# A change to a kernel

A Trainium2 kernel in Tile. Each change is traced through the code before it is run; then its result is given, and at the end why.

## The inputs

From the reference program:

~~~python
D_MODEL = 1024
BATCH = 1
SEQ = 512
DEPTH = 2
GRID_W = 64
CTX_LEN = 256
HEAD_DIM = 64
GROUP_WIDTH = D_MODEL // 4
MIX_WIDTH = 4 * GROUP_WIDTH
S5_WIDTH = GROUP_WIDTH
S5_CH = 16
S5_GROUPS = S5_WIDTH // S5_CH
S5_STATE = 64
NA_HEADS = GROUP_WIDTH // HEAD_DIM
NA_KR = 8
NA_KC = 16
GQA_Q_HEADS = GROUP_WIDTH // HEAD_DIM
GQA_KV_HEADS = max(GQA_Q_HEADS // 2, 1)
GQA_GROUP = GQA_Q_HEADS // GQA_KV_HEADS
GQA_BLOCK = 128
LRU_WIDTH = GROUP_WIDTH
LRU_BLOCKS = GROUP_WIDTH // HEAD_DIM
LRU_BLOCK_DIM = LRU_WIDTH // LRU_BLOCKS
LRU_CONV = 4
LRU_C = 8.0
D_FF = ((8 * D_MODEL // 3 + 127) // 128) * 128
FFN_RES = 0.5
ROPE_BASE = 10000.0
EPS = 1e-6
N_MOD = 9
IN_SPLITS = (S5_WIDTH,
             NA_HEADS * HEAD_DIM, NA_HEADS * HEAD_DIM, NA_HEADS * HEAD_DIM,
             GQA_Q_HEADS * HEAD_DIM, GQA_KV_HEADS * HEAD_DIM, GQA_KV_HEADS * HEAD_DIM,
             LRU_WIDTH, LRU_WIDTH)
IN_COLS = sum(IN_SPLITS)
~~~

The reference program's inputs, by name, type and shape:

~~~text
x: float32 [1, 512, 1024]
c: float32 [1, 1024]
ctx: float32 [1, 256, 1024]
c_ctx: float32 [1024]
w_ada: float32 [2, 1024, 9216]
b_ada: float32 [2, 9216]
g_ffn1: float32 [2, 1024]
w_ffn1_in: float32 [2, 1024, 5632]
w_ffn1_out: float32 [2, 2816, 1024]
g_mix: float32 [2, 1024]
w_in: float32 [2, 1024, 2048]
w_out: float32 [2, 1024, 1024]
s5_lambda_re: float32 [2, 2, 16, 64]
s5_lambda_im: float32 [2, 2, 16, 64]
s5_log_step: float32 [2, 2, 16]
s5_b_re: float32 [2, 2, 16, 64, 16]
s5_b_im: float32 [2, 2, 16, 64, 16]
s5_c_re: float32 [2, 2, 16, 16, 64]
s5_c_im: float32 [2, 2, 16, 16, 64]
s5_d: float32 [2, 256]
s5_w_glu: float32 [2, 256, 256]
na_rpb: float32 [2, 4, 15, 31]
gqa_q_norm: float32 [2, 64]
gqa_k_norm: float32 [2, 64]
lru_conv_w: float32 [2, 4, 256]
lru_conv_b: float32 [2, 256]
lru_w_a: float32 [2, 2, 4, 64, 64]
lru_b_a: float32 [2, 2, 256]
lru_w_x: float32 [2, 2, 4, 64, 64]
lru_b_x: float32 [2, 2, 256]
lru_lambda: float32 [2, 2, 256]
g_ffn2: float32 [2, 1024]
w_ffn2_in: float32 [2, 1024, 5632]
w_ffn2_out: float32 [2, 2816, 1024]
g_final: float32 [1024]
~~~

## The kernel

This version passes the check below. Parts that the changes do not touch are left out, as marked.

~~~python
import math
from contextlib import ExitStack, contextmanager
import numpy as np
import concourse.bass as bass
import concourse.tile as tile
from concourse import mybir
from concourse._compat import with_exitstack
F32 = mybir.dt.float32
F32R = mybir.dt.float32r
AF = mybir.ActivationFunctionType
ALU = mybir.AluOpType
P = 128
D = 1024
NT = D // P
TL = 512
TC = 256
TT = TL + TC
DFF = 2816
NFF = DFF // P
EPS = 1e-6
SLOTS = {"e": 8, "l": 12, "z": 5, "g": 16}
LOG2E = 1.0 / math.log(2.0)
LN2_1 = 0.693359375
LN2_2 = math.log(2.0) - LN2_1
ROUND = 12582912.0
FF = (5, 5, 4, 4, 4)
FINAL_AT = 2
SUMS_AT = 1
class Net:
    def __init__(self, ctx, tc, A, out):
# ... lines 31 to 33 left out
        self.const = ent(tc.tile_pool(name="const", bufs=1))
        self.small = ent(tc.tile_pool(name="small", bufs=4))
        self.wraw = ent(tc.tile_pool(name="wraw", bufs=3))
        self.wb = ent(tc.tile_pool(name="wb", bufs=2))
        self.psb = ent(tc.tile_pool(name="psb", bufs=2, space=bass.MemoryType.PSUM))
        self.psm = ent(tc.tile_pool(name="psm", bufs=2, space=bass.MemoryType.PSUM))
        self.pool = ent(tc.tile_pool(name="p", bufs=1))
        self.dram = ent(tc.tile_pool(name="dram", bufs=1, space=bass.MemoryType.DRAM))
        self.uid = 0
    def t(self, tag, dt=F32):
        return self.pool.tile([P, TT + 2], dt, name=self.nm(tag), tag=tag, bufs=SLOTS[tag])
    def bank(self, name, tag="psm"):
        return self.psm.tile([P, 512], F32, name=self.nm(name), tag=tag)
    def nm(self, s):
        self.uid += 1
        return f"{s}_{self.uid}"
    def setup(self):
        nc, c = self.nc, self.const
        self.ident = c.tile([P, P], F32, name="ident")
        nc.gpsimd.dma_start(self.ident, self.A["k_ident"])
        self.ones = c.tile([P, 1], F32, name="ones")
        nc.vector.memset(self.ones, 1.0)
        self.zero = c.tile([P, 1], F32, name="zero")
        nc.vector.memset(self.zero, 0.0)
        self.R = c.tile([P, TT], F32, name="R")
        self.ssq = c.tile([P, TT], F32, name="ssq")
        self.mods = [c.tile([P, 72, 2], F32, name=f"mods{l}") for l in range(2)]
        self.cols = [c.tile([P, P], F32, name=f"cols{l}") for l in range(3)]
        self.cos, self.sin = (c.tile([P, TL], F32, name=x) for x in ("cos", "sin"))
        self.perm = c.tile([P, P], F32, name="perm")
        self.bones = c.tile([P, 2], F32, name="bones")
# ... lines 65 to 99 left out
    def load_rpb(self):
        nc = self.nc
        m = 2 * 4 * 15 * 31
        self.rpb = self.dram.tile([m + 128], F32, name="rpb")
        z = self.const.tile([1, 64], F32, name="zrow")
        nc.vector.memset(z, 0.0)
        nc.sync.dma_start(self.rpb[0:64].unsqueeze(0), z)
        nc.sync.dma_start(self.rpb[64 + m:128 + m].unsqueeze(0), z)
        nc.sync.dma_start(self.rpb[64:64 + m].unsqueeze(0), self.A["na_rpb"].rearrange("l h a b -> (l h a b)").unsqueeze(0))
    ROWS = (("b_ada", 72), ("g_ffn1", 8), ("g_mix", 8), ("g_ffn2", 8), ("lru_conv_w", 8),
            ("lru_conv_b", 2), ("lru_b_a", 4), ("lru_b_x", 4), ("lru_lambda", 4))
    FIRST, REST = ROWS[:2], ROWS[2:]
    def load_vectors(self, l, names=None):
        nc, A = self.nc, self.A
        pk = self.small.tile([P, TT], F32, name=self.nm("pack"), tag="sq", bufs=2)[:, :P]
# ... lines 115 to 136 left out
        if l == 2:
            self.s2 = self.const.tile([P, NT, 2], F32, name="s2")
            for i in range(2):
                nc.scalar.activation(self.s2[:, :, i], self.cols[2][:, 8 * i:8 * i + 8], AF.Silu)
    def col(self, l, name, i=0, n=1):
        o = self.row0[name] + i
        return self.cols[l][:, o:o + n]
    def load_rows(self, t, b):
        raw = self.t("g")
        src = self.A["x"][0, t * P:(t + 1) * P, :] if t < 4 else self.A["ctx"][0, (t - 4) * P:(t - 3) * P, :]
        self.nc.sync.dma_start(raw[:, :512], src[:, b * 512:(b + 1) * 512])
        return raw
    def transpose_rows(self, raws):
        nc = self.nc
        self.h = []
        for j in range(NT):
            ps = self.psb.tile([P, 1024], F32, name=self.nm("px"), tag="psb")
            for t in range(6):
                o = (j % 4) * P
                nc.tensor.transpose(ps[:, t * P:(t + 1) * P], raws[j // 4][t][:, o:o + P], self.ident)
            h = self.t("e")
            (nc.vector.tensor_copy if j % 2 else nc.scalar.copy)(h[:, :TT], ps[:, :TT])
            self.h.append(h)
            self.sq_tile(j, TT, nc.vector)
    def park(self):
        self.hd = self.dram.tile([NT, P, TT], F32, name=self.nm("hd"))
        for j in range(NT):
            self.nc.sync.dma_start(self.hd[j], self.h[j][:, :TT])
    def unpark(self, j, nt):
        self.h[j] = self.t("e")
        self.nc.sync.dma_start(self.h[j][:, :nt], self.hd[j, :, :nt])
# ... lines 168 to 187 left out
        def done():
            ps, arow = st["ps"], self.t("z")[:, :512]
            nc.vector.memset(arow, 0.0)
            for q in range(groups):
                nc.scalar.copy(arow[32 * q:32 * q + 2, :], ps[32 * q:32 * q + 2, :])
            pt = self.bank("pt", "pst")
            for b in range(4):
                nc.tensor.transpose(pt[:, b * P:(b + 1) * P], arow[:, b * P:(b + 1) * P], self.ident)
            src = pt.rearrange("p (b q g r) -> p g q b r", b=4, g=kg, q=4 // kg)[:, :, :2, :, 0:2]
            self.ada_add(0, 4 * q0, [src[:, g] for g in range(kg)])
        return [lambda part=None, k=k: rows(k, part) for k in range(0, NT, 2)]
    def ada_add(self, l, c, parts):
        n = parts[0].shape[1] * parts[0].shape[2]
        out = self.mods[l][:, c:c + n, :].rearrange("p (q b) r -> p q b r", b=parts[0].shape[2])
        bias = self.col(l, "b_ada", c, n).rearrange("p (q b) -> p q b", b=parts[0].shape[2]).unsqueeze(3).to_broadcast(list(out.shape))
        for i, x in enumerate(parts):
            self.nc.vector.tensor_tensor(out, x, out if i else bias, ALU.add)
    def ada_steps(self, l, qs, ring=None):
        parts = [x for q in qs for x in self.ada_group(l, q, ring)]
        steps = []
        for i in range(0, len(parts), 3):
            first, second, _ = parts[i:i + 3]
            steps += [lambda f=first, d=parts[i - 1] if i else None: (d and d(), f()), second]
        return steps[:-1] + [lambda f=steps[-1], d=parts[-1]: (f(), d())]
    def ada_group(self, l, q, ring):
        nc = self.nc
        acc = []
        def rows(k0):
            raw = (ring() if ring else self.wraw).tile([P, 4, 512], F32, name=self.nm("wa"), tag="wraw")
            nc.sync.dma_start(raw, self.A["w_ada"][l, k0 * P:(k0 + 4) * P, q * 512:(q + 1) * 512].rearrange("(k p) c -> p k c", p=P))
            for k in range(4):
                for r in range(2):
                    s = self.s2[:, k0 + k, r:r + 1]
                    if k0 + k == 0:
                        if r and q % 2:
                            acc.append(self.ssq[:, :512])
                        elif r:
                            acc.append(self.accs.tile([P, 512], F32, name=self.nm("acc"), tag="acc"))
                        else:
                            acc.append(self.small.tile([P, TT], F32, name=self.nm("acc"), tag="sq", bufs=2)[:, :512])
# ... lines 228 to 230 left out
        def done():
            ps, arow = self.bank("pa")[:, :256], self.t("z")[:, :256]
            for i in range(4):
                nc.tensor.matmul(ps[32 * i:32 * i + 32], lhsT=self.ones.to_broadcast([P, 32]), rhs=acc[i // 2][:, i % 2 * 256:i % 2 * 256 + 256],
                                 start=True, stop=True)
            nc.scalar.copy(arow, ps)
            pt = self.bank("pt", "pst")[:, :256]
            for b in range(2):
                nc.tensor.transpose(pt[:, b * P:(b + 1) * P], arow[:, b * P:(b + 1) * P], self.ident)
            self.ada_add(l, 4 * q, [pt.rearrange("p (b r h x) -> p h b r x", b=2, r=2, h=2)[:, :, :, :, 0]])
        return [lambda: rows(0), lambda: rows(4), done]
    def gain_scale(self, l, gname, mi):
        gs = self.small.tile([P, NT, 2], F32, name=self.nm("gs"), tag="gs", bufs=2)
        g = self.col(l, gname, 0, 8).unsqueeze(2).to_broadcast([P, NT, 2])
        self.nc.vector.scalar_tensor_tensor(gs, self.mods[l][:, 8 * mi:8 * mi + 8, :], 1.0, g, ALU.add, ALU.mult)
        return gs
    def gate(self, l, mi, f):
        gt = self.small.tile([P, NT, 2], F32, name=self.nm("gt"), tag="gt", bufs=2)
        self.nc.vector.tensor_scalar_mul(gt, self.mods[l][:, 8 * mi:8 * mi + 8, :], f)
        return gt
    def segs(self, nt):
        return ((0, TL, 0),) if nt == TL else ((0, TL, 0), (TL, TT, 1))
    def hg_shift(self, j, l, mi):
        h, lo = self.hg[j]
        sh = self.mods[l][:, 8 * mi + j, :]
        self.nc.scalar.copy(h[:, 0:2], sh)
        self.nc.vector.tensor_sub(lo[:, 0:2], sh, h[:, 0:2].bitcast(F32))
    def hg_tile(self, j, l, mi, gs, nt):
# ... lines 259 to 271 left out
    def sq_tile(self, j, nt, eng=None):
        nc = self.nc
        if j == 0:
            nc.scalar.square(self.ssq[:, :nt], self.h[j][:, :nt])
        else:
            sq = self.small.tile([P, TT], F32, name=self.nm("sq"), tag="sq", bufs=2)
            nc.scalar.square(sq[:, :nt], self.h[j][:, :nt])
            (eng or nc.gpsimd).tensor_add(self.ssq[:, :nt], self.ssq[:, :nt], sq[:, :nt])
    def exp_small(self, pool, out, x):
        V, sh = self.nc.vector, list(out.shape)
        k, r, p = (pool.tile(sh, F32, name=self.nm(t), tag=t + str(sh[1]), bufs=1) for t in ("ex_k", "ex_r", "ex_p"))
        i = pool.tile(sh, mybir.dt.int32, name=self.nm("ex_i"), tag="ex_i" + str(sh[1]), bufs=1)
# ... lines 284 to 295 left out
    def rsqrt(self, r, src, scale):
        V, sh = self.nc.vector, list(r.shape)
        w, k = int(np.prod(sh[1:])), len(sh)
        v, t = (self.small.tile([P, 36 if k == 3 else 8], F32, name=self.nm(x), tag=x + str(k), bufs=1 if k == 3 else 2)[:, :w] for x in ("rs_v", "rs_t"))
# ... lines 300 to 309 left out
    def rms_factor(self, nt):
# ... lines 311 to 313 left out
        for i in range(n):
            nc.tensor.matmul(ps[:, i:i + 1], lhsT=self.ssq[:, i * P:(i + 1) * P], rhs=self.ones, start=True, stop=True)
        r = self.small.tile([P, 8], F32, name=self.nm("r6"), tag="r6")
        self.rsqrt(r[:, :n], ps[:, :n], 1.0 / D)
        for b in range(0, n, 4):
            m = min(4, n - b)
            pb = self.bank("pb", "pst")
            for i in range(m):
                nc.tensor.matmul(pb[:, i * P:(i + 1) * P], lhsT=r[:, b + i:b + i + 1].to_broadcast([P, P]), rhs=self.ident,
                                 start=True, stop=True)
            nc.scalar.copy(self.R[:, b * P:(b + m) * P], pb[:, :m * P])
    def wload(self, src, k0, kn, c0, cn=256, pool=None):
        raw = (pool or self.wraw).tile([P, kn, cn], F32, name=self.nm("wr"), tag="wraw")
        self.nc.sync.dma_start(raw, src[k0 * P:(k0 + kn) * P, c0:c0 + cn].rearrange("(k p) c -> p k c", p=P))
        return raw
    def wsplit(self, raw, kn, o):
        nc = self.nc
        hi = self.wb.tile([P, 8, P], F32R, name=self.nm("wh"), tag="wh")
        lo = self.wb.tile([P, 8, P], F32R, name=self.nm("wl"), tag="wl")
        nc.scalar.copy(hi[:, :kn], raw[:, :, o:o + P])
        nc.vector.tensor_sub(lo[:, :kn], raw[:, :, o:o + P], hi[:, :kn].bitcast(F32))
        return hi, lo
    def mm(self, chunks, w, xs, kn):
        nc = self.nc
        hi, lo = w
        for k in range(kn):
            xh, xl = xs(k)
            for i, (wt, xt) in enumerate(((hi, xl), (lo, xh), (hi, xh))):
                for dst, (a, b) in chunks:
                    nc.tensor.matmul(dst, lhsT=wt[:, k, :], rhs=xt[:, a:b], start=(k == 0 and i == 0),
                                     stop=(k == kn - 1 and i == 2))
    def hgx(self, k):
        return self.hg[k]
    def in_tile(self, w, nt):
        ps = self.psb.tile([P, 1024], F32, name=self.nm("pi"), tag="psb")
        self.mm(self.in_chunks(ps, nt), w, self.hgx, NT)
        return ps
    def in_chunks(self, ps, nt):
        return (ps[:, 254:512], (0, 258)), (ps[:, 512:256 + nt], (258, nt + 2))
    def in_pair(self, wa, wb, nt, late):
        ps = [self.psb.tile([P, 1024], F32, name=self.nm("pi"), tag="psb") for _ in range(2)]
        for i in (1, 0):
            for p, w in zip(ps, (wa, wb)):
                self.mm(self.in_chunks(p, nt)[i:i + 1], w, self.hgx, NT)
            if i:
                late()
        return ps
    def ffn(self, l, w_in, w_out, gate, nt, finish, hooks=(), late=None, ring=None):
# ... lines 362 to 364 left out
        def pair(f):
            if f >= NFF:
                return
            raws[f] = (self.wload(w_in, 0, NT, f * P), self.wload(w_in, 0, NT, DFF + f * P))
        def ff_in(f):
# ... lines 370 to 373 left out
            if late and f == 0:
                pa, pb = self.in_pair(self.wsplit(ra, NT, o), self.wsplit(rb, NT, o), nt, late)
                parts = ((0, nt, pb[:, 256:256 + nt]),)
            else:
                pa = self.in_tile(self.wsplit(ra, NT, o), nt)
                if f == 0:
                    pb, pc = self.bank("pi"), self.bank("pi")
                    self.mm(((pb[:, 254:512], (0, 258)), (pc[:, :nt - 256], (258, nt + 2))), self.wsplit(rb, NT, o), self.hgx, NT)
                    parts = ((0, 256, pb[:, 256:512]), (256, nt, pc[:, :nt - 256]))
                else:
                    pb = self.in_tile(self.wsplit(rb, NT, o), nt)
                    parts = ((0, nt, pb[:, 256:256 + nt]),)
            bc = self.small.tile([P, 2], F32, name=self.nm("bc"), tag="bc")
            ta = self.t("z")
# ... lines 388 to 394 left out
            for a, b, i in self.segs(nt):
                nc.vector.scalar_tensor_tensor(tb[:, a:b], tb[:, a:b], pb[:, 254 + i:255 + i], ta[:, a:b], ALU.add, ALU.mult)
            uh = self.t("l", F32R)
            ul = self.t("l", F32R)
            nc.scalar.copy(uh[:, :nt], tb[:, :nt])
            nc.gpsimd.tensor_sub(ul[:, :nt], tb[:, :nt], uh[:, :nt].bitcast(F32))
            return uh, ul
        u = {0: ff_in(0)}
        f0 = 0
        for gi, fn in enumerate(FF):
# ... lines 405 to 417 left out
            for j in range(NT):
# ... lines 419 to 421 left out
                ps = self.psb.tile([P, 1024], F32, name=self.nm("po"), tag="psb")
# ... lines 423 to 431 left out
    def residual(self, j, ps, gate, nt):
        for a, b, i in self.segs(nt):
            self.nc.vector.scalar_tensor_tensor(self.h[j][:, a:b], ps[:, a:b], gate[:, j, i:i + 1], self.h[j][:, a:b],
                                                ALU.mult, ALU.add)
    def last_group(self, w_out, f0, fn, raw, ring, u, gate):
        self.tok = [[self.t("g")[:, :512] for _ in range(2)] for _ in range(4)]
        ws = []
        H = TL // 2
# ... lines 440 to 443 left out
        for hf in range(2):
            c = slice(hf * H, hf * H + H)
            for j in range(NT):
                ps = self.bank("po")[:, :H] if j % 2 else self.psb.tile([P, 1024], F32, name=self.nm("po"), tag="psb")[:, :H]
# ... lines 448 to 456 left out
    def split_kept(self, raw, kn, j):
        nc = self.nc
        o = j % 2 * P
        if j < 2 or j > 5:
            if o == 0:
                self.pair = [self.wb.tile([P, 8, P], F32R, name=self.nm(t), tag=t).rearrange("p a c -> p (a c)")[:, :kn * 256]
# ... lines 463 to 466 left out
        src = raw[:, :, o:o + P]
        nc.scalar.copy(hi, src)
        nc.vector.tensor_sub(lo, src, hi.bitcast(F32))
        return hi, lo
    def final_tile(self, j, hf, c):
        nc, end = self.nc, j == NT - 1
        sq = self.ssq[:, c]
        if j:
            sq = self.small.tile([P, TT], F32, name=self.nm("sq"), tag="sq", bufs=2)[:, c]
# ... lines 476 to 480 left out
        end = end and hf
# ... lines 482 to 488 left out
        for i in range(2):
            nc.tensor.transpose(ps[:, i * P:(i + 1) * P], hs[:, i * P:(i + 1) * P], self.ident)
        for i in range(2):
            (nc.scalar.copy if i or end or not hf else nc.vector.tensor_copy)(self.tok[2 * hf + i][j // 4][:, j % 4 * P:j % 4 * P + P],
                                                                    ps[:, i * P:(i + 1) * P])
    def sums(self, hf, c):
        nc = self.nc
        ps = self.bank("pr", "psm")
        for i in range(2):
            for k, t in enumerate((self.ssq[:, c], self.sq)[:hf + 1]):
                nc.tensor.matmul(ps[:, i:i + 1], lhsT=t[:, i * P:(i + 1) * P], rhs=self.ones, start=(k == 0), stop=(k == hf))
        self.r = self.small.tile([P, 8], F32, name=self.nm("r6"), tag="r6")
        self.rsqrt(self.r[:, :2], ps[:, :2], 1.0 / D)
    def final(self, hf):
        nc = self.nc
        for i in range(2):
            for b in range(2):
                t, o = self.tok[2 * hf + i][b], (2 * hf + i) * P
                if (i + b) % 2:
                    nc.scalar.activation(t, t, AF.Copy, scale=self.r[:, i:i + 1])
                else:
                    nc.vector.tensor_scalar_mul(t, t, self.r[:, i:i + 1])
                (nc.scalar if b and hf else nc.sync).dma_start(self.out[0, o:o + P, b * 512:(b + 1) * 512], t)
# ... lines 512 to 516 left out
AHEAD = 2000
GLU_AT = 8
UNITS = (3, 1)
SPLIT_AT = 3
MIX_AT = 2
FIRST_UNITS = 1
LAG = 0
LAGS = (0, 2, 3)
class Mixer:
    def __init__(self, net, l, need_ctx):
        self.n, self.l, self.need_ctx = net, l, need_ctx
        self.nc, self.tc, self.A = net.nc, net.tc, net.A
        self.pin = net.tc.keep_in_program_order
        self.ntq = TT if need_ctx else TL
        self.Y = [None] * NT
        self.out = {}
        self.parts = {}
    def t(self, tag, dt=F32, w=TT):
        return self.n.t(tag, dt)[:, :w]
    def psb(self, name):
        return self.n.psb.tile([P, 1024], F32, name=self.n.nm(name), tag="psb")
    def small_t(self, w, tag, bufs=6):
        return self.n.small.tile([P, w], F32, name=self.n.nm(tag), tag=tag, bufs=bufs)
    def unit_t(self, tag, bufs=3):
        return self.X.tile([P, TT], F32, name=self.n.nm(tag), tag=tag, bufs=bufs)
    def run(self, w_in, w_out, gate, finish):
        n, nt = self.n, self.ntq
        self.w_in = w_in
        n.park()
        side = self.beside()
        for i, (jt, m, tag, way) in enumerate(self.TILES):
            if i % 2 == 0:
                with self.tc.high_priority(offset=AHEAD):
                    raw = n.wload(self.w_in, 0, NT, (jt - jt % 2) * P)
            with self.tc.high_priority(offset=AHEAD):
                w = n.wsplit(raw, NT, (i % 2) * P)
            self.out[jt] = self.evac(n.in_tile(w, TT if m else nt), TT if m else nt, tag, way)
            for f in side.get(i, ()):
                f()
        for _ in self.units:
            pass
        self.scratch(None)
        self.out_proj(w_out, gate, finish)
    def scratch(self, name):
        if hasattr(self, "X"):
            self.held.__exit__(None, None, None)
        if name:
            self.held = self.tc.tile_pool(name=self.n.nm(name), bufs=1, reuse_waits="tile")
            self.X = self.held.__enter__()
    TILES = ((0, 1, "e", 0), (1, 1, "e", 0), (12, 1, "e", 0), (13, 1, "e", 0), (8, 0, "e", 0), (9, 0, "e", 0),
             (10, 1, "e", 0), (11, 1, "e", 0), (14, 0, "e", 0), (15, 0, "e", 0), (2, 0, "l", -1), (3, 0, "l", -1),
             (4, 1, "l", 1), (5, 1, "l", 1), (6, 1, "l", 1), (7, 1, "l", 1))
    def beside(self):
        self.scratch("x5")
        lru, s5 = self.lru(), self.s5()
        self.units = self.attention()
        step = lambda g, k=1: lambda: [next(g) for _ in range(k)]
        side = {1: [self.s5_in], 2: [step(lru), step(s5)], 3: [step(s5), step(lru)], 4: [step(s5), step(lru, 2)],
                5: [step(s5), step(lru)], 6: [step(s5), step(lru, 2)], 7: [step(s5), step(lru), self.gqa_norm],
                8: [step(s5)], 9: [step(s5), self.gqa_turn], 10: [step(s5), self.lru_gate],
                11: [lambda: self.scratch("pp"), step(self.units, FIRST_UNITS)]}
        for i in range(12, 15):
            side[i] = [step(self.units, UNITS[self.l])]
        side[8 if self.need_ctx else 9].insert(1, self.gqa_scale)
        return side
    def evac(self, ps, nt, tag, way):
        n, nc = self.n, self.nc
        with self.tc.high_priority(offset=AHEAD):
            bc = n.small.tile([P, 2], F32, name=n.nm("bc"), tag="bc")
            nc.vector.tensor_copy(bc, ps[:, 254:256])
            out = self.t(tag)
            if way:
                rows = lambda v: v[:, :TL].rearrange("p (r c) -> p r c", r=8)
                nc.vector.tensor_mul(by_columns(out[:, :TL], way), rows(ps[:, 256:256 + TL]), rows(n.R))
                if nt > TL:
                    nc.vector.tensor_mul(out[:, TL:nt], ps[:, 256 + TL:256 + nt], n.R[:, TL:nt])
            else:
                nc.vector.tensor_mul(out[:, :nt], ps[:, 256:256 + nt], n.R[:, :nt])
            for a, b, i in n.segs(nt):
                nc.scalar.activation(out[:, a:b], out[:, a:b], AF.Identity, bias=bc[:, i:i + 1])
        return out
    def split(self, src, nt, tag="l", slow=False):
        nc = self.nc
        hi, lo = self.t("l", F32R), self.t(tag, F32R)
        if slow:
            nc.gpsimd.tensor_scalar(hi[:, :nt], src[:, :nt], 1.0, None, ALU.mult)
        else:
            nc.scalar.copy(hi[:, :nt], src[:, :nt])
        (nc.gpsimd if slow else nc.vector).tensor_sub(lo[:, :nt], src[:, :nt], hi[:, :nt].bitcast(F32))
        return hi, lo
    def lru(self):
# ... lines 608 to 610 left out
        for gi, w in enumerate((A["lru_w_a"], A["lru_w_x"])):
            t = self.t("l", w=512).rearrange("p (k c) -> p k c", c=P)
            nc.gpsimd.memset(t, 0.0)
            for b in range(2):
                src = bass.AP(w.tensor, w[l, 0, b].offset, [[64, 64], [8192, 4], [1, 64]])
                nc.sync.dma_start(t[64 * b:64 * b + 64, :, 64 * b:64 * b + 64], src)
            wl.append(t)
# ... lines 618 to 625 left out
        for ct in range(2):
# ... lines 627 to 635 left out
            for dr in range(2):
                k = dr * 2 + ct
                r, i = [], []
                for gi, out in enumerate((r, i)):
                    o = self.t("l")
                    for a, b, _ in n.segs(TT):
                        ps = n.bank("pl", "pst")[:, :b - a]
                        nc.tensor.matmul(ps, lhsT=wl[gi][:, k, :], rhs=xc[:, a:b], start=True, stop=True)
                        nc.scalar.activation(o[:, a:b], ps, AF.Tanh, scale=0.5, bias=hb[:, 4 * gi + k:4 * gi + k + 1])
                    out.append(o)
# ... lines 646 to 667 left out
        yield
    def lru_gate(self):
        nc, nt = self.nc, self.ntq
        for ct in range(2):
            g, y = self.out[14 + ct], self.t("z")
            nc.scalar.activation(g[:, :nt], g[:, :nt], AF.Gelu_apprx_tanh)
            nc.gpsimd.tensor_mul(y[:, :nt], self.hl[ct][:, :nt], g[:, :nt])
            self.Y[6 + ct] = y
# ... lines 676 to 694 left out
    def scores(self, dst, q, k, a, b):
        kh, kl = k
        self.pin(self.nc.tensor.matmul(dst, lhsT=q, rhs=kl[:, a:b], start=True, stop=False))
        self.pin(self.nc.tensor.matmul(dst, lhsT=q, rhs=kh[:, a:b], start=False, stop=True))
    def softmax(self, p, s, acc, bias=None, r=-1.0):
        nc = self.nc
        mx = self.small_t(1, "mx")
        if bias is None:
            bias = self.n.zero.to_broadcast(list(s.shape))
        nc.vector.tensor_tensor_reduce(p, s, bias, r, 3.0e38, ALU.add, ALU.min, accum_out=mx)
        nc.scalar.activation(p, p, AF.Exp, bias=mx, scale=-1.0, accum_out=acc)
    def transposed(self, dst, blocks, scalar, then=lambda i: i, tag="pst"):
        n, nc = self.n, self.nc
        ps = n.bank("pt", tag)
        for i, blk in enumerate(blocks):
            then(nc.tensor.transpose(ps[:, i * P:(i + 1) * P], blk, n.ident))
        w = len(blocks) * P
        (nc.scalar.copy if scalar else nc.vector.tensor_copy)(dst, ps[:, :w])
    def attention(self):
        todo, at = [], {}
# ... lines 715 to 737 left out
            def first(u=u, score=score):
                if u == 0:
                    st["sm"] = self.small_t(8, "sm", 3)
                st[u] = score(st["sm"][:, u:u + 1])
            def second(u=u, blocks=blocks):
                p = st[u]
                pt = self.unit_t("PT", 4)
                h = (blocks + 1) // 2 if blocks > 4 else blocks
                for c, b in enumerate(range(0, blocks, h)):
                    self.transposed(pt[:, b * P:(b + h) * P], [p[:, i * P:(i + 1) * P] for i in range(b, b + h)], (c + u) % 2, self.pin)
                st[u] = pt
            def third(u=u, blocks=blocks):
                if u == 0:
                    st["o"] = self.n.bank("po")
                if u % 2:
                    for i in range(blocks):
                        for hh in range(2):
                            self.pin(self.nc.tensor.matmul(self.part_of(st["o"], u - 1 + hh), lhsT=units[u - 1 + hh][2](i),
                                                           rhs=st[u - 1 + hh][:, i * P:(i + 1) * P], start=(i == 0), stop=(i == blocks - 1)))
                if u == m - 1:
                    done(st["o"], self.factors(st["sm"], m))
            out.append((first, second, third))
        return out
    def part_of(self, o, u):
        a, c = u % 2 * 64, u // 2 * P
        return o[a:a + 64, c:c + P]
    def factors(self, sm, m):
        n, nc = self.n, self.nc
        rs = self.small_t(8, "rs", 2)
        nc.vector.reciprocal(rs[:, :m], sm[:, :m])
        ps = n.bank("py", "pst")
        for u in range(m):
            nc.tensor.matmul(self.part_of(ps, u), lhsT=rs[:, u:u + 1].to_broadcast([P, 64]), rhs=n.ident, start=True, stop=True)
        f = self.t("e", w=512)[:, :64 * m]
        nc.scalar.copy(f, ps[:, :64 * m])
        return f
    def ctx_units(self, qs, ks, vs, y, r=lambda qi, hh: -1.0):
# ... lines 775 to 778 left out
            def score(acc, qi=qi, hh=hh):
                ps = self.psb("pc")
                self.scores(ps[:, :TC], qs(hh)[:, TL + qi * P:TL + (qi + 1) * P], ks(hh), TL, TT)
                p = self.unit_t("P")
                self.softmax(p[:, :TC], ps[:, :TC], acc, r=r(qi, hh))
                return p
            units.append((score, 2, lambda i, hh=hh: vs(i, hh)))
        return self.group(units, lambda o, r: nc.vector.tensor_mul(y()[:, TL:TT], o[:, :TC], r[:, :TC]))
    def gqa_norm(self):
        n, nc = self.n, self.nc
        self.gts = [self.out[k] for k in (8, 9, 10)]
        self.nts = (self.ntq, self.ntq, TT)
        self.gq = self.small_t(1, "gq", 1)
        nc.vector.tensor_scalar_mul(self.gq, n.col(self.l, "qk", 0), -0.125)
        pn = n.bank("pn", "pst")
        at = [sum(m // P for m in self.nts[:i]) for i in range(4)]
        for i, (src, m) in enumerate(zip(self.gts, self.nts)):
            sq = self.t("l")
            nc.scalar.square(sq[:, :m], src[:, :m])
            for b in range(m // P):
                o = 2 * (at[i] + b)
                nc.tensor.matmul(pn[:, o:o + 2], lhsT=sq[:, b * P:(b + 1) * P], rhs=n.bones, start=True, stop=True)
        nb = at[3]
        r = n.small.tile([P, 18, 2], F32, name=n.nm("rq"), tag="rq", bufs=1)
        n.rsqrt(r[:, :nb], pn[:, :2 * nb].rearrange("p (b h) -> p b h", h=2), 1.0 / 64)
        self.rq = [r[:, at[i]:at[i + 1]] for i in range(3)]
        for src, m in zip(self.gts[:2], self.nts):
            nc.scalar.activation(src[:, :m], src[:, :m], AF.Copy, scale=self.gq)
        self.rx = self.t("l")
        with self.tc.high_priority(offset=AHEAD):
            nc.scalar.copy(self.rx[:, :TT].rearrange("p (b h c) -> p b h c", h=2, c=64),
                           self.rq[2].unsqueeze(3).to_broadcast([P, 6, 2, 64]))
        v = self.out[11]
        self.gv = self.t("l")
        for b in range(0, 6, 3):
            self.transposed(self.gv[:, b * P:(b + 3) * P], [v[:, i * P:(i + 1) * P] for i in range(b, b + 3)], 1, tag="psm")
    def gqa_scale(self):
        n, nc = self.n, self.nc
        src = self.gts[2]
        for a, b, _ in n.segs(TT):
            pb = n.bank("pb", "pst")
            for o in range(a, b, P):
                nc.tensor.matmul(pb[:, o - a:o - a + P], lhsT=self.rx[:, o:o + P], rhs=n.ident, start=True, stop=True)
            nc.vector.scalar_tensor_tensor(src[:, a:b], src[:, a:b], n.col(self.l, "qk", 1), pb[:, :b - a], ALU.mult, ALU.mult)
    def gqa_turn(self):
        n, nc = self.n, self.nc
        for src in self.gts:
            pr = n.bank("pr", "pst")
            nc.tensor.matmul(pr, lhsT=n.perm, rhs=src[:, :TL], start=True, stop=True)
            tmp = self.t("l")
            nc.vector.tensor_mul(tmp[:, :TL], pr, n.sin)
            nc.gpsimd.tensor_mul(src[:, :TL], src[:, :TL], n.cos)
            nc.gpsimd.tensor_add(src[:, :TL], src[:, :TL], tmp[:, :TL])
    def stack_q(self, src, nt, scale=1.0, tag="g"):
        nc, out = self.nc, []
        for hh in range(2):
            a, b = 64 * hh, 64 - 64 * hh
            q = self.n.t(tag, F32R)
            nc.scalar.activation(q[a:a + 64, :nt], src[a:a + 64, :nt], AF.Copy, scale=scale)
            nc.vector.scalar_tensor_tensor(q[b:b + 64, :nt], src[a:a + 64, :nt], scale, q[a:a + 64, :nt].bitcast(F32),
                                           ALU.mult, ALU.subtract)
            out.append(q)
        return out
    def stack_k(self, src, hh, tag="g"):
        nc = self.nc
        a, b = 64 * hh, 64 - 64 * hh
        kh, kl = self.n.t(tag, F32R), self.n.t(tag, F32R)
        nc.scalar.copy(kh[a:a + 64, :TT], src[a:a + 64, :])
        nc.vector.tensor_sub(kl[a:a + 64, :TT], src[a:a + 64, :], kh[a:a + 64, :TT].bitcast(F32))
        for k in (kh, kl):
            nc.gpsimd.dma_start(k[b:b + 64, :TT], k[a:a + 64, :TT])
        return kh, kl
    def stack_ks(self, src):
        nc = self.nc
        kh, kl, kh2, kl2 = (self.n.t("g", F32R) for _ in range(4))
        nc.scalar.copy(kh[:, :TT], src)
        nc.vector.tensor_sub(kl[:, :TT], src, kh[:, :TT].bitcast(F32))
        for k, k2 in ((kh, kh2), (kl, kl2)):
            for a in (0, 64):
                nc.gpsimd.dma_start(k2[a:a + 64, :TT], k[64:128, :TT])
            nc.gpsimd.dma_start(k[64:128, :TT], k[0:64, :TT])
        return (kh, kl), (kh2, kl2)
    def gqa(self, kv):
# ... lines 862 to 864 left out
        def keys():
            keep["k"] = self.stack_k(self.gts[2], kv, tag)
            self.Y[4 + kv] = self.t("l")
        def queries():
            keep["q"] = self.stack_q(self.gts[kv], nt, tag=tag)
        def v(kt, hh=0):
            return self.gv[:, kt * P + kv * 64:kt * P + kv * 64 + 64]
        units = []
        for u in range(8):
            qi, hh = u // 2, u % 2
            def score(acc, qi=qi, hh=hh):
                ps = self.psb("ps")
                for a, b, _ in n.segs(TT):
                    self.scores(ps[:, a:b], keep["q"][hh][:, qi * P:(qi + 1) * P], keep["k"], a, b)
                p = self.unit_t("P")
                self.softmax(p, ps[:, :TT], acc, r=self.rq[kv][:, qi, hh:hh + 1])
                return p
            units.append((score, 6, v))
        todo = self.group(units, lambda o, r: nc.vector.tensor_mul(self.Y[4 + kv][:, :TL], o, r))
        if self.need_ctx:
            todo = mixed(todo, self.ctx_units(lambda hh: keep["q"][hh], lambda hh: keep["k"], lambda i, hh: v(4 + i),
                                              lambda: self.Y[4 + kv], lambda qi, hh: self.rq[kv][:, 4 + qi, hh:hh + 1]))
        return [keys, queries], todo
    W0 = (32, 24, 8, 0)
    MV = (2, 1, 1, 0)
    def na_gather(self, head):
        nc, d = self.nc, self.n.rpb
        g = self.t("e")
        rows = g[:, :384].rearrange("(c r) x -> r c x", r=8)
        for rq in range(8):
            src = bass.AP(d.tensor, d.offset + 64 + ((self.l * 4 + head) * 15 + 7 - rq) * 31 - 16, [[1, 16], [31, 8], [1, 48]])
            nc.sync.dma_start(rows[rq].rearrange("c (k m) -> c k m", k=8), src)
        return g[:, :384].rearrange("p (k m) -> p k m", k=8)
    def na_bias(self, gs, v):
        G = self.nc.gpsimd
        bt = [self.t("e", w=512) for _ in range(2)]
        m0 = (16, 8, 0)[v]
        for hh in range(2):
            G.memset(bt[hh][:, 256:512], 0.0)
            G.tensor_add(bt[hh][:, :256].rearrange("p (m k) -> p m k", k=8), gs[hh][:, :, m0:m0 + 32].rearrange("p k m -> p m k"),
                         self.mask[:, v * 256:v * 256 + 256].rearrange("p (m k) -> p m k", k=8))
        return bt
    def na(self, ht):
# ... lines 908 to 910 left out
        def bias():
            if ht == 0:
                self.mask = self.t("e")
                nc.sync.dma_start(self.mask, self.A["k_mask"].rearrange("p v k -> p (v k)"))
            keep["gs"] = [self.na_gather(2 * ht + hh) for hh in range(2)]
        def keys():
            keep["k"] = self.stack_ks(self.out[4 + ht])
        def queries():
            keep["q"] = self.stack_q(self.out[2 + ht], nt, 0.125)
        def values():
            v = self.out[6 + ht]
            keep["v"] = [self.t("l") for _ in range(2)]
            for i in range(3):
                self.transposed(keep["v"][i // 2][:, i % 2 * 384:i % 2 * 384 + 384], [v[:, o:o + P] for o in offs[3 * i:3 * i + 3]], i % 2)
        def v_at(i, hh):
            return keep["v"][i // 6][:, i % 6 * P + 64 * hh:i % 6 * P + 64 * hh + 64]
# ... lines 927 to 929 left out
            def score(acc, qi=qi, hh=hh):
                if qi != 2 and hh == 0:
                    keep["b"] = self.na_bias(keep["gs"], self.MV[qi])
                w = self.W0[qi] * 8
                ps = self.psb("ps")[:, :512]
                q = keep["q"][hh][:, qi * P:(qi + 1) * P]
                self.scores(ps[:, :256], q, keep["k"][hh], w, w + 256)
                self.scores(ps[:, 256:512], q, keep["k"][hh], TL, TT)
                p = self.unit_t("P")[:, :512]
                self.softmax(p, ps, acc, keep["b"][hh])
                return p
            units.append((score, 4, lambda i, qi=qi, hh=hh: v_at(self.W0[qi] // 8 + 2 * i if i < 2 else 5 + i, hh)))
        def y():
            if self.Y[2 + ht] is None:
                self.Y[2 + ht] = self.t("l")
            return self.Y[2 + ht]
        def done(o, r):
            nc.vector.tensor_mul(y()[:, :TL].rearrange("p (r c) -> p r c", r=8), by_columns(o, -1), by_columns(r, -1))
        todo = self.group(units, done)
        if self.need_ctx:
            todo = mixed(todo, self.ctx_units(lambda hh: keep["q"][hh], lambda hh: keep["k"][hh], lambda i, hh: v_at(7 + i, hh), y))
        return [bias, keys, queries, values], todo
    def s5_in(self):
        n, nc = self.n, self.nc
        self.ud = n.dram.tile([16, 16, 8, P], F32, name=n.nm("s5u"))
        for i in range(2):
            for hf in range(2):
                usc = self.t("z", w=512)
                v = [list(x) for x in usc.ap]
                for c0, a, b in ((32, 0, TL), (0, TL, TT), (96, TL, TT)):
                    out = bass.AP(usc.tensor, usc.offset + 3 * P + c0, [v[0], [1, (b - a) // 8], [-P, 4]])
                    nc.scalar.copy(out, self.out[i][:, a:b].rearrange("p (c s) -> p c s", s=8)[:, :, 4 * hf:4 * hf + 4])
                nc.sync.dma_start(self.ud[8 * i:8 * i + 8, :, 4 - 4 * hf:8 - 4 * hf].rearrange("g h s c -> (g h) (s c)"), usc)
    def s5(self):
        n, nc, co, X = self.n, self.nc, self.n.s5c[self.l], self.X
        V, G = nc.vector, nc.gpsimd
        self.yd = n.dram.tile([16, 16, 8, 96], F32, name=n.nm("s5y"))
        nch = 96 if self.need_ctx else 64
        def x(shape, tag, bufs):
            return X.tile(shape, F32, name=n.nm(tag), tag=tag, bufs=bufs)
        def first(pr):
            g0 = 2 * pr
            U, T = x([P, 2, P], "U", 2), x([P, 2, P], "T", 2)
# ... lines 973 to 976 left out
            for d in range(2):
# ... lines 978 to 980 left out
                C, S = tab[:, 0], tab[:, 1]
                px = n.bank("px")
                for g in range(2):
                    nc.tensor.matmul(px[:, g * NC5:(g + 1) * NC5], lhsT=W[:, 0, g], rhs=U[:, g, 33 * d:33 * d + NC5],
                                     start=True, stop=True)
                pv = px[:, :2 * NC5]
                tz = self.t("z")
# ... lines 988 to 993 left out
                for g in range(2):
                    c = slice(g * NC5, (g + 1) * NC5)
                    rho = co.rho[:, 16 * d + g0 + g:16 * d + g0 + g + 1].to_broadcast([P, NC5])
                    V.tensor_tensor_scan(w(z[:, c]), rho, w(t1[:, c]), 0.0, ALU.mult, ALU.add)
                V.tensor_mul(t2[0:64], z[64:128], S[64:128])
# ... lines 999 to 1004 left out
        def second(g0, U, T, Gs, Ws):
            py = n.bank("py")
            yv = py[:, :256].rearrange("p (g c) -> p g c", g=2)
            for g in range(2):
                gf, gr = (z[:, g * NC5:(g + 1) * NC5] for z in Gs)
                cf, cr = (W[:, 1, g] for W in Ws)
                nc.tensor.matmul(yv[:, g, 0:96], lhsT=T[:, g], rhs=U[:, g, 0:96], start=True, stop=False)
                nc.tensor.matmul(yv[:, g, 1:96], lhsT=cf, rhs=gf, start=False, stop=False)
                nc.tensor.matmul(yv[:, g, 32:96], lhsT=cr, rhs=gr[:, 0:64], start=False, stop=True)
                if self.need_ctx:
                    nc.tensor.matmul(yv[:, g, 96:127], lhsT=cr, rhs=gr[:, 64:95], start=True, stop=True)
            Y = x([P, 2, 96], "Y", 2)
            nc.scalar.copy(Y[:, :, 0:64], yv[:, :, 32:96])
            if self.need_ctx:
                nc.scalar.copy(Y[:, :, 64:96], yv[:, :, 0:32])
                V.tensor_add(Y[:, :, 64:95], Y[:, :, 64:95], yv[:, :, 96:127])
            for g in range(2):
                nc.sync.dma_start(self.yd[g0 + g].rearrange("h t c -> t h c")[:, :, :nch], Y[:, g, :nch])
        prev = None
        for pr in range(9):
            cur = first(pr) if pr < 8 else None
            if prev:
                with self.tc.high_priority(offset=-LAG):
                    second(*prev)
            prev = cur
# ... lines 1030 to 1052 left out
    ORDER = (6, 7, 0, 1, 4, 5, 2, 3)
    def part(self, k):
        self.parts[k] = self.split(self.Y[k], self.ntq, "l" if k in (4, 5, 2) else "z", k in self.ORDER[:4])
    def out_proj(self, w_out, gate, finish):
# ... lines 1057 to 1060 left out
        for j in range(NT):
# ... lines 1062 to 1064 left out
            ps = self.psb("po")
            if j < 2 and not self.need_ctx:
                two.append((hi, lo, ps))
                if j:
# ... lines 1069 to 1076 left out
    def out_products(self, hi, lo, ps, cs, pin):
        for c in cs:
            k = self.ORDER[c]
            xh, xl = self.parts[k]
            for i, (wt, xt) in enumerate(((hi, xl), (lo, xh), (hi, xh))):
                for a, b, _ in self.n.segs(self.ntq):
                    pin(self.nc.tensor.matmul(ps[:, a:b], lhsT=wt[:, k, :], rhs=xt[:, a:b], start=(c == 0 and i == 0),
                                              stop=(c == NT - 1 and i == 2)))
    def out_end(self, j, ps, gate, finish):
        n, nt = self.n, self.ntq
        n.unpark(j, nt)
        n.residual(j, ps, gate, nt)
        finish(j)
def mixed(units, more):
    for i in range(0, len(more), 2):
        at = MIX_AT + 2 * i
        units[at:at] = more[i:i + 2]
    return units
def rev(ap):
    (p, (st, cnt)) = [list(x) for x in ap.ap]
    return bass.AP(ap.tensor, ap.offset + (cnt - 1) * st, [p, [-st, cnt]])
def by_columns(ap, way):
    st = [list(x) for x in ap.ap]
    return bass.AP(ap.tensor, ap.offset + (504 if way < 0 else 0), [st[0], [1, 8], [8 * way, 64]])
def tables():
    f = (10000.0 ** (-np.arange(16, dtype=np.float32) / np.float32(16))).astype(np.float32)
# ... lines 1103 to 1135 left out
class S5Coef:
    def __init__(self, net, l):
        self.n, self.l = net, l
        self.nc, self.tc, self.A = net.nc, net.tc, net.A
        d = net.dram
        self.wd = d.tile([P, 16, 2, 2, P], F32, name=f"s5w{l}")
        self.tab = d.tile([P, 16, 2, 2 * NC5], F32, name=f"s5tab{l}")
        self.kk = d.tile([16, 16, 240], F32, name=f"s5k{l}")
        self.td = d.tile([P, 16, P], F32, name=f"s5td{l}")
    def steps(self):
        pool = lambda x: self.tc.tile_pool(name=self.n.nm(x), bufs=1, reuse_waits="tile")
        def first():
            self.pa, self.pw = pool("s5a"), pool("s5b")
            self.Z, self.W = self.pa.__enter__(), self.pw.__enter__()
            self.base()
        def second():
            self.tables()
            self.pw.__exit__(None, None, None)
            self.pw = pool("s5c")
            self.W = self.pw.__enter__()
        def last():
            self.toeplitz()
            self.pw.__exit__(None, None, None)
            self.pa.__exit__(None, None, None)
# ... lines 1160 to 1165 left out
    def s(self, tag, w=32):
        return self.W.tile([P, w], F32, name=self.n.nm(tag), tag=tag)
    def base(self):
        n, nc, A, l = self.n, self.nc, self.A, self.l
        V = nc.vector
        if not hasattr(n, "sgn"):
            n.sgn = n.const.tile([P, 1], F32, name="sgn")
            nc.scalar.dma_start(n.sgn, A["k_sgn"])
            n.halfpi = n.const.tile([P, 1], F32, name="halfpi")
# ... lines 1175 to 1180 left out
        dt = self.s("dt")
        nc.scalar.dma_start(dt, A["s5_log_step"][l].rearrange("d g -> (d g)").unsqueeze(0).to_broadcast([P, 32]))
        n.exp_small(self.W, dt, dt)
        ps = n.bank("pl")
# ... lines 1185 to 1222 left out
        self.fr, self.fi = (self.Z.tile([P, 32], F32, name=n.nm(x_), tag=x_) for x_ in ("frz", "fiz"))
        V.tensor_copy(self.fr, fr)
        V.tensor_scalar(self.fi, fi, sgn, -1.0, ALU.mult, ALU.mult)
        AR, AI = (self.Z.tile([P, 9, 32], F32, name=n.nm(x_), tag=x_) for x_ in ("AR", "AI"))
# ... lines 1227 to 1244 left out
        self.rho = n.const.tile([P, 32], F32, name=f"rho{l}")
        V.tensor_mul(self.rho, t, t)
    def load(self, d):
# ... lines 1248 to 1253 left out
        if d == 0:
            dc, self.skip = self.s("dc", 16), self.W.tile([P, 16, 16], F32, name=n.nm("skip"), tag="skip")[:16]
# ... lines 1256 to 1264 left out
    def bc(self, d):
        n, nc = self.n, self.nc
        V = nc.vector
        def t(tag):
            return self.W.tile([P, 16, 16], F32, name=n.nm(tag), tag=tag)
        B = [b.rearrange("p (g h) -> p g h", h=16) for b in self.B]
# ... lines 1271 to 1284 left out
    def tables(self):
        n, nc = self.n, self.nc
        V, G = nc.vector, nc.gpsimd
        pc, ps_ = (self.W.tile([P, 7, 16], F32, name=n.nm(x), tag=x) for x in ("pwc", "pws"))
# ... lines 1289 to 1294 left out
        def square(c1, s1, c0, s0):
            V.tensor_mul(t, s0, s0)
            V.scalar_tensor_tensor(s1, s0, 2.0, c0, ALU.mult, ALU.mult)
            V.tensor_mul(c1, c0, c0)
            V.tensor_sub(c1, c1, t)
# ... lines 1300 to 1305 left out
        for g in range(0, 16, 4):
            tb = [self.W.tile([P, 4, NC5], F32, name=n.nm(x), tag=x) for x in ("tbc", "tbs", "tbt")]
            C, S, T = tb
# ... lines 1309 to 1323 left out
            N = self.W.tile([P, 4, NC5], F32, name=n.nm("tbn"), tag="tbn")
# ... lines 1325 to 1333 left out
    def weights(self, g0):
        n, nc = self.n, self.nc
        G = nc.gpsimd
# ... lines 1337 to 1340 left out
        def t(tag):
            return self.W.tile([P, 2, P], F32, name=n.nm(tag), tag=tag)
        T = t("wt")
        def powers(M, s0, step):
            v = [list(x) for x in M.ap]
            return bass.AP(M.tensor, M.offset + s0 * 32 + g0, [v[0], [1, 2], [32 * step, 8], [0, 16]])
        def combine(out, src, s0, step):
            a, b = (z[:, gl:gl + 2].unsqueeze(2).to_broadcast(sh) for z in src)
            G.tensor_mul(w4(T), powers(self.AI, s0, step), b)
            G.tensor_mul(w4(out), powers(self.AR, s0, step), a)
            G.tensor_add(out, out, T)
        W = t("ww0")
# ... lines 1353 to 1363 left out
        if g0 == 0:
            self.K = self.W.tile([P, 32, 16], F32, name=n.nm("K"), tag="K")
# ... lines 1366 to 1368 left out
        wt = self.W.tile([P, 256], F32, name=n.nm("wtr"), tag="wtr")
# ... lines 1370 to 1372 left out
        CW = t("ww1")
        combine(CW, self.CC, 1 if d == 0 else 8, 1 if d == 0 else -1)
        nc.sync.dma_start(self.wd[:, g0 // 2, 1], CW)
    def toeplitz(self):
        nc, K = self.nc, self.K
        nc.vector.tensor_add(K[0:16, 0:16], K[0:16, 0:16], K[0:16, 16:32])
        nc.vector.tensor_add(K[0:16, 0:16], K[0:16, 0:16], self.skip)
        for d in range(2):
            for s in range(d, 8):
                o = (7 + s if d == 0 else 7 - s) * 16
                nc.sync.dma_start(self.kk[:, :, o:o + 16].rearrange("g h x -> h g x"), K[16 * s:16 * s + 16, 16 * d:16 * d + 16])
        kk = self.kk
        for s in range(8):
            src = bass.AP(kk.tensor, kk.offset + 16 * s, [[240, 16], [3840, 16], [1, P]])
            nc.sync.dma_start(self.td[16 * s:16 * s + 16], src)
# ... lines 1388 to 1391 left out
def spread(hooks, steps, first=0):
    ends = [sum(FF[:i + 1]) - 1 for i in range(len(FF))]
    free = [f for f in range(first, NFF) if f not in ends]
    for i, s in enumerate(steps):
        hooks[free[i * len(free) // len(steps)]].append(s)
@with_exitstack
def body(ctx: ExitStack, tc: tile.TileContext, A, out):
    n = Net(ctx, tc, A, out)
    n.setup()
    n.s5c = [S5Coef(n, l) for l in range(2)]
    for l in range(2):
        last = l == 1
        hooks = [[] for _ in range(NFF)]
        if l == 0:
            for i, f in enumerate(n.ada_steps(0, (4, 5))):
                hooks[1 + i].append(f)
            spread(hooks, n.ada_steps(0, range(6, 18)), 5)
        else:
            spread(hooks, n.ada_steps(1, range(ADA_2, 18)))
        for i, st in enumerate(n.s5c[l].steps()):
            hooks[S5_FIRST[i] if i < 3 else S5_AT + (i - 3) * S5_BY // 20].append(st)
        st = {}
        def fin(j, l=l, key="mix", gname="g_mix", m=3, nt=TT):
            if j == 0:
                st[key] = n.gain_scale(l, gname, m + 1)
            n.hg_tile(j, l, m, st[key], nt)
        with tc.tile_pool(name=n.nm("accs"), bufs=1, reuse_waits="tile") as n.accs:
            n.ffn(l, A["w_ffn1_in"][l], A["w_ffn1_out"][l], lambda: n.gate(l, 2, 0.5), TT, fin, hooks,
                  None if l else n.setup_rest)
        n.rms_factor(TT)
        nt = TL if last else TT
        mx = Mixer(n, l, not last)
        mx.run(A["w_in"][l], A["w_out"][l], n.gate(l, 5, 1.0), lambda j: fin(j, l, "ffn2", "g_ffn2", 6, nt))
        n.rms_factor(nt)
        hooks = [[] for _ in range(NFF)]
        ring = []
        if not last:
            spread(hooks, n.ada_steps(1, range(ADA_2), lambda: ring[0]))
        end = None if last else lambda j: fin(j, 1, "ffn1", "g_ffn1", 0, TT)
        with tc.tile_pool(name=n.nm("ring"), bufs=3 if last else 2, reuse_waits="tile") as more, \
                tc.tile_pool(name=n.nm("accs"), bufs=1, reuse_waits="tile") as n.accs:
            ring.append(more)
            n.ffn(l, A["w_ffn2_in"][l], A["w_ffn2_out"][l], lambda: n.gate(l, 8, 0.5), nt, end, hooks, ring=more if last else None)
        if not last:
            n.rms_factor(TT)
_INS = ["x", "c", "ctx", "c_ctx", "w_ada", "b_ada", "g_ffn1", "w_ffn1_in", "w_ffn1_out", "g_mix", "w_in", "w_out",
# ... lines 1438 to 1440 left out
def kernel(**inputs):
# ... lines 1442 to 1447 left out
    for name, a in given.items():
        arrays[f"in_{name}_dram"] = a
        A[name] = nc.dram_tensor(f"in_{name}_dram", a.shape, mybir.dt.from_np(a.dtype), kind="ExternalInput").ap()
    out = nc.dram_tensor("out_0_dram", (1, TL, D), F32, kind="ExternalOutput").ap()
# ... lines 1452 to 1456 left out
~~~

## The check

Each version is built for the chip and then run in the instruction-level simulator with its race detector on. The run must end, and the outputs must be finite and agree with the reference within bounds. A version can fail by a data race, a semaphore race, a deadlock, NaN or inf, wrong values, a read of memory that it has not written, or a refusal by the build. The simulator fills memory that was never written with NaN and refuses most reads of bytes that still belong to an earlier tile. Tile gives a tile its slot at its first write; tiles of one tag take their slots in the order in which the code first writes them, while other ready work may be reordered; a deadlock over slots is found when the kernel is built. The race detector takes semaphore waits and drains, with what follows from them, as order. Queue order serves between TensorE's matmuls and transposes, except in the row-tile case below; on another engine it does not order a compute instruction's write after an earlier compute instruction's read, whatever the distance. It also counts as data races, when nothing orders them, two engines on one PSUM bank and 32-partition quadrant, reads included; two matmuls from different row tiles of one tiling mode into one bank and quadrant; and two Pool instructions in which different Q7 cores both read or both write the same 16 partitions, the cores being counted from each operand's start partition. A wait on an engine's compute instruction covers its earlier compute instructions. Most reads of SBUF or PSUM bytes last written under another tensor's name are refused, padding included.

## Change 1, to the kernel above

~~~diff
--- before.py
+++ after.py
@@ -573,11 +573,10 @@
         step = lambda g, k=1: lambda: [next(g) for _ in range(k)]
         side = {1: [self.s5_in], 2: [step(lru), step(s5)], 3: [step(s5), step(lru)], 4: [step(s5), step(lru, 2)],
                 5: [step(s5), step(lru)], 6: [step(s5), step(lru, 2)], 7: [step(s5), step(lru), self.gqa_norm],
-                8: [step(s5)], 9: [step(s5), self.gqa_turn], 10: [step(s5), self.lru_gate],
+                8: [step(s5), self.gqa_scale], 9: [step(s5), self.gqa_turn], 10: [step(s5), self.lru_gate],
                 11: [lambda: self.scratch("pp"), step(self.units, FIRST_UNITS)]}
         for i in range(12, 15):
             side[i] = [step(self.units, UNITS[self.l])]
-        side[8 if self.need_ctx else 9].insert(1, self.gqa_scale)
         return side
     def evac(self, ps, nt, tag, way):
         n, nc = self.n, self.nc
@@ -804,10 +803,6 @@
         self.rq = [r[:, at[i]:at[i + 1]] for i in range(3)]
         for src, m in zip(self.gts[:2], self.nts):
             nc.scalar.activation(src[:, :m], src[:, :m], AF.Copy, scale=self.gq)
-        self.rx = self.t("l")
-        with self.tc.high_priority(offset=AHEAD):
-            nc.scalar.copy(self.rx[:, :TT].rearrange("p (b h c) -> p b h c", h=2, c=64),
-                           self.rq[2].unsqueeze(3).to_broadcast([P, 6, 2, 64]))
         v = self.out[11]
         self.gv = self.t("l")
         for b in range(0, 6, 3):
@@ -818,7 +813,7 @@
         for a, b, _ in n.segs(TT):
             pb = n.bank("pb", "pst")
             for o in range(a, b, P):
-                nc.tensor.matmul(pb[:, o - a:o - a + P], lhsT=self.rx[:, o:o + P], rhs=n.ident, start=True, stop=True)
+                nc.tensor.matmul(pb[:, o - a:o - a + P], lhsT=self.rq[2][:, o // P].unsqueeze(2).to_broadcast([P, 2, 64]), rhs=n.ident, start=True, stop=True)
             nc.vector.scalar_tensor_tensor(src[:, a:b], src[:, a:b], n.col(self.l, "qk", 1), pb[:, :b - a], ALU.mult, ALU.mult)
     def gqa_turn(self):
         n, nc = self.n, self.nc
~~~

### Trace

1. The diff, hunk by hunk.
- `beside`: `gqa_scale` goes into `side[8]` after `step(s5)` for both layers. The conditional `insert(1, ...)` is removed.
- `gqa_norm`: `self.rx`, one tile of tag "l", and its high-priority ScalarE copy are removed.
- `gqa_scale`: the stationary operand changes from `self.rx[:, o:o + P]` to a broadcast view of `self.rq[2]`. The PSUM tag "pst", the output slices and `n.ident` stay.

2. Placement. For l=0, `need_ctx` is true, and `insert(1, ...)` into `[step(s5)]` already gave `[step(s5), gqa_scale]`; the order is unchanged. For l=1, the old list was `side[9] = [step(s5), gqa_scale, gqa_turn]`; now the scale runs one tile earlier. Are its inputs traced by then? `run` fills `self.out[jt]` before the side functions of trip i. TILES[6] has jt=10, so `self.out[10]` exists from trip 6; `gqa_norm` at trip 7 sets `self.gts` and `self.rq`. Trip 8 follows both.

3. Must the scale precede the turn? `n.col(self.l, "qk", 1)` is a per-partition gain and `n.perm` mixes partitions, so the order matters. Trip 8 precedes trip 9 in both layers, and both rewrite `src` in place, so Tile tracks the dependency.

4. Shape of the new operand. `r` is [P, 18, 2] and `self.rq[2] = r[:, at[2]:at[3]]`. For l=0, m = (768, 768, 768), so at = 0, 6, 12, 18. For l=1, m = (512, 512, 768), so at = 0, 4, 8, 14. Either way `rq[2]` is [P, 6, 2]. Then `[:, o // P]` gives [P, 2], `unsqueeze(2)` gives [P, 2, 1], and the broadcast gives [P, 2, 64], which is 128 columns against an output of 128 partitions.

5. Trips. The segments of TT are (0, 512) and (512, 768). First trip: o=0, index 0, destination `pb[:, 0:128]`. Middle: o=384, index 3, destination 384:512. Last: o=640, index 5, destination 128:256. No index passes 5.

6. Values. The old copy wrote `rx` as "(b h c)", so column o + 64h + c held `rq[2][:, b, h]` with b = o/128. The new view's column 64h + c is `rq[2][:, o // P, h]`: the same number. With the identity as moving operand, out[m, n] is the factor of token n and head m // 64, as before. Both sources are F32, so no rounding is added or lost.

7. Can TensorE take a stationary operand with two free dims, the inner step zero? The page on SBUF describes an operand as one start address with step/count pairs up to 4-D, partitions from dim 0 alone, and reports stationary operands with a later dim measured. Here dim 0 steps the tile's row, then [1, 2] and [0, 64]. A zero step on a stationary F32 operand already appears in `r[:, b + i:b + i + 1].to_broadcast([P, P])` in `rms_factor`. A builder rule on exactly two dims is not printed; that leaves a small residue.

8. Who writes the bytes? `n.rsqrt(r[:, :nb], ...)` covers indices 0 to nb-1, with nb = 18 or 14, so `at[2]:at[3]` is fully written under the name "rq". Its body is partly left out, but the same slice fed the removed copy. TensorE now reads what rsqrt wrote; Tile traces the access and puts the wait on it.

9. Does the life of "rq", bufs=1, grow into trouble? Layer 1's write waits for layer 0's readers. Layer 0's scores read `rq[kv]` in attention, later than `gqa_scale`, so the last reader is unchanged in kind and no cycle closes.

10. Slots of "l", 12 of them. One tile with a life from trip 7 to `gqa_scale` is gone, and nothing else is added. Slots come from a free pool, so every later "l" tile meets equal or lower pressure. No other printed use of `self.rx` remains; `attention` and `gqa` are partly left out.

11. PSUM "pst", bufs=2. Each call of `gqa_scale` takes two banks, each filled by matmuls and drained by `scalar_tensor_tensor`. For l=1 they now come before trip 9's s5 step. They need only `rq`, `ident`, `src` and `col`, all from earlier trips, so they wait on nothing later in "pst" order. The matmul writes and the VectorE read share a bank but are tracked by Tile. The vector op has one PSUM tensor input, `pb`.

12. Weighing. No fault was found. The riskiest new access is the three-dim zero-step `lhsT`; the 4-D operand encoding and the 2×64 = 128 count close it, save for an unseen builder check. The slot shift in "l" comes second and only frees space. The forecast is that the version passes.

Verdict before the run: it passes the check (chance of passing: 89 in 100).

### Result

The version was refused by the build.

~~~text
AssertionError: matmul: the stationary operand (lhsT) lowers to [[36, 128], [1, 2], [0, 64]], which must be a [K, M] pattern with exactly one free dimension (got 3 dims including the partition dim); slice or rearrange lhsT so its free dims merge (the compiler back end: "RHS AP can only have one free dimension")
  line 1448, in kernel: body(tc, A, out)
  line 1419, in body: mx.run(A["w_in"][l], A["w_out"][l], n.gate(l, 5, 1.0), lambda j: fin(j, l, "ffn2", "g_ffn2", 6, nt))
  line 555, in run: f()
  line 816, in gqa_scale: nc.tensor.matmul(pb[:, o - a:o - a + P], lhsT=self.rq[2][:, o // P].unsqueeze(2).to_broadcast([P, 2, 64]), rhs=n.ident, start=True, stop=True)
~~~

## Trying a fix

The message refuses the stationary operand of the matmul in `gqa_scale`: `lhsT` lowers to [[36, 128], [1, 2], [0, 64]], three dims where [K, M] allows one free dimension. `rq` has 18 * 2 = 36 elements per partition. `self.rq[2][:, o // P]` leaves two heads with step 1, and `unsqueeze(2).to_broadcast([P, 2, 64])` adds 64 with step 0. Steps 1 and 0 cannot merge into one stride over 128 columns. The changed `lhsT` set this off; the removed `rx` had held those columns contiguously. A repair needs one free dimension per operand. Restoring `rx` would undo the change, so each head gets its own broadcast and 64 output partitions, the form `factors` already uses. No other printed matmul takes such a view.

~~~diff
--- before.py
+++ after.py
@@ -814,5 +814,7 @@
             pb = n.bank("pb", "pst")
             for o in range(a, b, P):
-                nc.tensor.matmul(pb[:, o - a:o - a + P], lhsT=self.rq[2][:, o // P].unsqueeze(2).to_broadcast([P, 2, 64]), rhs=n.ident, start=True, stop=True)
+                for h in range(2):
+                    nc.tensor.matmul(pb[64 * h:64 * h + 64, o - a:o - a + P], lhsT=self.rq[2][:, o // P, h:h + 1].to_broadcast([P, 64]),
+                                     rhs=n.ident, start=True, stop=True)
             nc.vector.scalar_tensor_tensor(src[:, a:b], src[:, a:b], n.col(self.l, "qk", 1), pb[:, :b - a], ALU.mult, ALU.mult)
     def gqa_turn(self):
~~~

Each `lhsT` is now a [P, 1] slice broadcast to [P, 64], with one free dimension of step 0. The two heads write partitions 0:64 and 64:128, so `scalar_tensor_tensor` still finds every value. The matmul count of `gqa_scale` grows from 6 to 12. Both column tiles use all 128 rows, and each matmul is a complete group, so cleared bits lose nothing. The remaining risk is a hidden ordering or slot fault from the earlier scale in layer 1; it looks small. Chance of passing: 91 in 100.

The patched version passed the check.

The run confirms that the split `lhsT` builds and that the whole version then passes the simulator check, the earlier scale in layer 1 included; the patched version was not run on a chip. The patch cures the fault and keeps both parts of the change, with `rx` still gone. It gives up the single product per block. "A repair needs one free dimension per operand" is too wide: the message limits only the stationary operand, `lhsT`.

## Why change 1 failed

The deciding rule is the builder's: in a matmul without a DoubleRow `perf_mode`, as here, a stationary operand must lower to exactly one free dimension. Two free dims with counts above 1 merge only if the outer step equals the inner step times the inner count; here that product is 0 × 64 = 0. The rule comes from the build message. Before the change, the ScalarE copy took the multi-dim broadcast, and `self.rx[:, o:o + P]` gave TensorE a flat row.

On a chip. The build refuses this version, so no program exists and nothing reaches a chip.

The trace in hindsight. Step 7 asked the right question and closed it wrongly. It rested on step/count pairs up to 4-D, which describe operands in general, and on `r[:, b + i:b + i + 1].to_broadcast([P, P])`, which has one free dim and so shows only that a zero step is legal. It then called the dim count "a small residue", and step 12 let the encoding and the 2×64 = 128 count close it save for an unseen builder check. Counting M is not counting free dims.

The printed code gave hints, not the rule: the removed copy laid the factors out flat; `factors` and `done` in `ada_group` broadcast a single column; and other printed stationary operands, such as `wt[:, k, :]` and `W[:, 0, g]`, each keep one free dim. The stationary reads with a later step that the Trainium skill reports in "SBUF — State Buffer" concern the chip's addressing and do not overrule this builder rule. The findings on indices, values and placement in steps 2 to 6 agree with the code, and the pass of the patched version is consistent with them.

To carry over. When a change gives a matmul without a DoubleRow `perf_mode` a new view as its stationary operand, broadcast or not, write out its step/count pairs and check that the free dims merge into one. A matching total of columns does not show this.
